# A change to a kernel

A Trainium2 kernel in Tile. Each change is traced through the code before it is run; then its result is given, and at the end why.

## The inputs

From the reference program:

~~~python
D_MODEL = 2048
BATCH = 1
SEQ = 256
DEPTH = 1
HEAD_DIM = 128
N_HEADS = 4
BRANCH_WIDTH = N_HEADS * HEAD_DIM
N_BRANCHES = 4
DIFF_DIM = HEAD_DIM // 2
IDX_HEADS = 16
IDX_DIM = 64
TOPK_MAX = 256
DILATED_CONFIGS = ((128, 1), (512, 4), (2048, 16))
N_BUCKETS = 32
MAX_DISTANCE = 2048
BLOCK_Q = 128
RMS_EPS = 1e-6
N_BIAS_HEADS = 3 * N_HEADS
QKV_COLS = 3 * BRANCH_WIDTH
IN_SIZES = (N_BRANCHES * BRANCH_WIDTH, N_BRANCHES * D_MODEL, QKV_COLS, IDX_HEADS * IDX_DIM,
            IDX_DIM, IDX_HEADS, QKV_COLS, N_HEADS, QKV_COLS, QKV_COLS)
IN_OFFSETS = tuple(int(o) for o in np.cumsum(IN_SIZES)[:-1])
N_IN = int(sum(IN_SIZES))
kernel_name = 'hybrid_dsa_fox_diff_dilated_gated'
_drawn_inputs = setup_inputs
def setup_inputs(seed: int = 0) -> dict:
    key = jax.random.key(seed)
    ks = jax.random.split(key, 13)
    def nrm(k, shape, scale):
        return scale * jax.random.normal(k, shape, jnp.float32)
    return {
        'x': nrm(ks[0], (BATCH, SEQ, D_MODEL), 1.0),
        'norm_w': 1.0 + nrm(ks[1], (DEPTH, D_MODEL), 0.05),
        'w_in': nrm(ks[2], (DEPTH, D_MODEL, N_IN), D_MODEL ** -0.5),
        'fox_b_f': 4.0 + nrm(ks[3], (DEPTH, N_HEADS), 1.0),
        'diff_lq1': nrm(ks[4], (DEPTH, DIFF_DIM), 0.1),
        'diff_lk1': nrm(ks[5], (DEPTH, DIFF_DIM), 0.1),
        'diff_lq2': nrm(ks[6], (DEPTH, DIFF_DIM), 0.1),
        'diff_lk2': nrm(ks[7], (DEPTH, DIFF_DIM), 0.1),
        'diff_subln_w': 1.0 + nrm(ks[8], (DEPTH, HEAD_DIM), 0.05),
        'w_branch': nrm(ks[9], (DEPTH, N_BRANCHES, BRANCH_WIDTH, D_MODEL), BRANCH_WIDTH ** -0.5),
        'w_out': nrm(ks[10], (DEPTH, D_MODEL, D_MODEL), D_MODEL ** -0.5),
        'rel_bias': nrm(ks[11], (N_BUCKETS, N_BIAS_HEADS), 0.5),
        'final_norm_w': 1.0 + nrm(ks[12], (D_MODEL,), 0.05),
    }
def setup_inputs(seed=0):
    import zlib
    import numpy as np
    out = dict(_drawn_inputs(seed))
    spreads = {}
    factors = {'diff_lk1': 7.163, 'diff_lq2': 7.573, 'diff_lk2': 2.886, 'diff_subln_w': 4.313}
    for name, (base, spread) in spreads.items():
        noise = np.random.default_rng([zlib.crc32(name.encode()), seed]).standard_normal(out[name].shape)
        drawn = base * np.exp(spread * noise) if base else spread * noise
        out[name] = jnp.asarray(drawn.astype(out[name].dtype))
    for name, factor in factors.items():
        out[name] = (out[name] * factor).astype(out[name].dtype)
    return out
~~~

## The kernel

This version passes the check below. Parts that the changes do not touch are left out, as marked.

~~~python
import math
from collections import deque
from contextlib import ExitStack
import numpy as np
import concourse.bass as bass
import concourse.tile as tile
from concourse import mybir
from concourse.masks import make_identity
from concourse._compat import with_exitstack
F32 = mybir.dt.float32
F32R = mybir.dt.float32r
AF = mybir.ActivationFunctionType
ALU = mybir.AluOpType
P = 128
S = 256
D = 2048
KC = D // P
NH = 4
IH = 16
NB = 4
EPS = 1e-6
LAMBDA_INIT = 0.8 - 0.6 * math.exp(-0.0)
NEG = -1.0e30
FILL = -1.0e37
# ... lines 25 to 33 stand in the diff
SIZES = (2048, 8192, 1536, 1024, 64, 16, 1536, 4, 1536, 1536)
OFFS = [0]
for _s in SIZES:
    OFFS.append(OFFS[-1] + _s)
(O_Z, O_G, O_DSA, O_IQ, O_IK, O_IW, O_FOX, O_FF, O_DIFF, O_DIL) = OFFS[:10]
NBUCKETS = 32
VLEN = 383
# ... lines 41 to 44 left out
def shape_constants():
    oh = np.zeros((NBUCKETS + 2, VLEN), np.float32)
    for i in range(VLEN):
# ... lines 48 to 52 left out
        mult = int(d <= 128) + int(d % 4 == 0) + int(d % 16 == 0)
        oh[NBUCKETS + 1, i] = math.log(mult) if mult else NEG
# ... lines 55 to 59 left out
class Raw:
    def __init__(self, slot, src, k0, nk, c0, n):
        self.slot, self.src, self.k0, self.nk, self.c0, self.n = slot, src, k0, nk, c0, n
        self.tile = self.then = None
class Unit:
    def __init__(self, raw, mm, post=(), need=(), start=(), pre=(), frees=None, loads=None):
        self.raw, self.k0, self.nk, self.n = raw, raw.k0, raw.nk, raw.n
        self.mm, self.post = mm, list(post)
        self.need, self.start, self.pre = list(need), list(start), list(pre)
# ... lines 69 to 75 stand in the diff
    def lo(self, k):
# ... lines 77 to 83 stand in the diff
    nc = tc.nc
    x = x[0]
    w_in = w_in[0]
    w_out = w_out[0]
    w_branch = w_branch[0]
    out = out[0]
    const = ctx.enter_context(tc.tile_pool(name="const", bufs=1))
    big = ctx.enter_context(tc.tile_pool(name="big", bufs=1))
    wp = ctx.enter_context(tc.tile_pool(name="wp", bufs=3))
    pm = ctx.enter_context(tc.tile_pool(name="pm", bufs=1, space=bass.MemoryType.PSUM))
    pa = ctx.enter_context(tc.tile_pool(name="pa", bufs=4, space=bass.MemoryType.PSUM))
    dram = ctx.enter_context(tc.tile_pool(name="dram", bufs=1, space=bass.MemoryType.DRAM))
    actx = ExitStack()
    at = actx.enter_context(tc.tile_pool(name="at", bufs=1))
# ... lines 98 to 100 left out
    def main_ps(name):
        i = banks.popleft()
        ps = pm.tile([P, 512], F32, name=name, tag=f"pm{i}")
        bank_of[id(ps)] = (i, ps)
        return ps
    def done(*tiles):
        for ps in tiles:
            if id(ps) in bank_of:
                banks.append(bank_of.pop(id(ps))[0])
    def att_ps(name):
        return pa.tile([P, 512], F32, name=name, tag="pa")
    waiting = [deque() for _ in range(SLOTS)]
    def load(r, parts=1, part=None):
        if not part:
            r.tile = wp.tile([P, 2048], F32, name="raw", tag=f"raw{r.slot}", bufs=1)
        step = r.nk // parts
        for i in range(0, r.nk, step) if part is None else (part * step,):
            dst = r.tile[:, i * r.n:(i + step) * r.n].rearrange("p (k n) -> p k n", k=step)
            rows = slice((r.k0 + i) * P, (r.k0 + i + step) * P)
            pieces = r.c0 if isinstance(r.c0, tuple) else ((r.c0, r.n),)
            o = 0
            for c, n in pieces:
                with nc.allow_non_contiguous_dma(reason="a few narrow columns"):
                    nc.sync.dma_start(dst[:, :, o:o + n],
                                      r.src[rows, c:c + n].rearrange("(k p) n -> p k n", p=P))
                o += n
        if r.then:
            r.then()
    def free(raws):
        for r in raws:
            if waiting[r.slot]:
                load(waiting[r.slot].popleft())
    def plus(to, of, op=ALU.add):
        nc.vector.tensor_tensor(to.tile, of.tile, to.tile, op=op)
    def plus_dram(to, of):
# ... lines 136 to 160 stand in the diff
    ones = const.tile([P, P], F32, name="ones")
    nc.vector.memset(ones, 1.0)
    ident = const.tile([P, P], F32, name="ident")
    make_identity(nc, ident)
    mhalf = const.tile([P, 4], F32, name="mhalf")
    nc.gpsimd.memset(mhalf, -0.5)
    tri = const.tile([P, P], F32, name="tri")
    nc.gpsimd.affine_select(out=tri, in_=ones, compare_op=ALU.is_ge, fill=0.0, base=0,
                            pattern=[[1, P]], channel_multiplier=-1)
    def row_bcast(name, src, n):
        t_ = const.tile([P, n], F32, name=name)
        nc.gpsimd.dma_start(t_, bass.AP(tensor=src.tensor, offset=src.offset, ap=[[0, P], [1, n]]))
        return t_
    oh_sb = at.tile([34, VLEN], F32, name="oh_sb", tag="rel", bufs=2)
    nc.gpsimd.dma_start(oh_sb, oh)
    co_sb = const.tile([34, 13], F32, name="co_sb")
    nc.gpsimd.dma_start(co_sb, co)
    nc.gpsimd.dma_start(co_sb[0:32, 0:12], rel_bias)
    bf_sb = row_bcast("bf_sb", fox_b_f, 4)
    lam_in = at.tile([P, 4, 64], F32, name="lam_in", tag="t256", bufs=4)
    for i, s_ in enumerate((lq1, lk1, lq2, lk2)):
        nc.gpsimd.dma_start(lam_in[:, i], bass.AP(tensor=s_.tensor, offset=s_.offset,
                                                  ap=[[0, P], [1, 64]]))
# ... lines 184 to 190 stand in the diff
        nc.sync.dma_start(xs[:, :, sl], x[:, sl].rearrange("(t p) d -> p t d", p=P))
    def prep_x(i):
        tps = {}
        for c in (2 * i, 2 * i + 1):
            tps[c] = att_ps("tp")
            for t in range(2):
                nc.tensor.transpose(tps[c][:, t * P:(t + 1) * P], xs[:, t, c * P:(c + 1) * P], ident)
        for c, tp in tps.items():
            src = tp[:, :S]
            nc.scalar.activation(hT[:, c, 0], src, AF.Copy, scale=nwT[:, c:c + 1])
            nc.vector.scalar_tensor_tensor(hT[:, c, 1], src, nwT[:, c:c + 1],
                                           hT[:, c, 0].bitcast(F32),
                                           op0=ALU.mult, op1=ALU.subtract)
    ssq = const.tile([P, 2], F32, name="ssq")
    rst = const.tile([P, 2], F32, name="rst")
    rst8 = const.tile([P, 2], F32, name="rst8")
    rsth = const.tile([P, 2], F32, name="rsth")
# ... lines 208 to 215 left out
        nc.gpsimd.tensor_scalar(rst8, rst, 0.125, None, op0=ALU.mult)
        nc.gpsimd.tensor_scalar(rsth, rst, HSCALE, None, op0=ALU.mult)
# ... lines 218 to 229 left out
    V = {}
    def toeplitz(dst, h, n):
        nc.gpsimd.dma_start(dst, bass.AP(tensor=vdr.tensor, offset=vdr.offset + h * VLEN,
                                         ap=[[1, P], [VLEN, n], [1, S]]))
# ... lines 234 to 258 left out
    def tok_units(src, c0, act, slots, evict, name, need=(), start=()):
        st = {}
        units = []
        nk = 4 * len(slots)
        for i, slot in enumerate(slots):
            def mm(u, h, k0=4 * i):
                if k0 + h == 0:
                    st["ps"] = [main_ps(name) for _ in range(2)]
# ... lines 267 to 273 left out
    def tok_mm(ps, u, h, act, k0, nk, t, cols=slice(None)):
# ... lines 275 to 278 left out
    def three(ps, act, u, k, first, last, cols=slice(None), on=False):
# ... lines 280 to 283 left out
    def T_hi(ps, u, k0, j, k, m=P):
# ... lines 285 to 287 left out
    def T_lo(ps, u, k0, j, k, m=P):
        nc.tensor.matmul(ps[:m, :S], u.lo(k)[:, j * P:j * P + m], hT[:, k0 + k, 0],
                         start=False, stop=k0 + k == KC - 1)
    def T_units(c0, evict, name, slots, ps_of=main_ps):
        st = {}
        units = []
        for k0 in range(0, KC, 4):
            def mm(u, h, between=None, k0=k0):
                if k0 + h == 0:
                    st["ps"] = [ps_of(name) for _ in range(4)]
                ps = st["ps"]
                for f in (T_hi, T_lo):
                    for k in (2 * h, 2 * h + 1):
                        for j in range(4):
                            f(ps[j], u, k0, j, k)
                        if between is not None:
                            between()
                            between = None
            units.append(Unit(Raw(slots[k0 // 4], w_in, k0, 4, c0, 512), mm))
        units[-1].post += [lambda: evict(st["ps"]), lambda: done(*st["ps"])]
        return units
    def add_halves(dst, ps, scale=None, m=P):
        tmp = at.tile([P, S], F32, name="halves", tag="t256", bufs=4)
        if scale is None:
            nc.scalar.activation(tmp[:m], ps[:m, S:], AF.Copy)
            nc.vector.tensor_tensor(dst, ps[:m, :S], tmp[:m], op=ALU.add)
        else:
# ... lines 315 to 349 stand in the diff
        def plain(k0, two):
            def mm(u, h):
                for t, bank in enumerate(two):
                    new = bank not in st
                    if new:
                        st[bank] = main_ps(name)
                    act = whole(t, k0)
                    for k in (2 * h, 2 * h + 1):
# ... lines 358 to 400 stand in the diff
            self.d1, self.d2 = self.dst()
            nc.scalar.activation(self.d2[:, 0], ps, AF.Copy, scale=self.s2[:, 0:1])
        def u2(self, ps):
            d = self.d2[:, 0]
            nc.vector.scalar_tensor_tensor(d, ps, self.s2[:, 0:1], d, op0=ALU.mult,
                                           op1=ALU.subtract)
        def u3(self, ps):
            nc.scalar.activation(self.d2[:, 1], ps, AF.Copy, scale=self.s2[:, 1:2])
        def c12(self, ps):
            d = self.d2[:, 0]
            nc.vector.scalar_tensor_tensor(d, ps, self.s2[:, 0:1], d, op0=ALU.mult,
                                           op1=ALU.subtract)
        def c22(self, ps):
            d = self.d2[:, 1]
            nc.vector.scalar_tensor_tensor(d, ps, self.s2[:, 1:2], d, op0=ALU.mult,
                                           op1=ALU.subtract)
        def c11(self, ps):
            d = self.d1[:, 0]
            nc.vector.scalar_tensor_tensor(d, ps, self.s1[:, 0:1], d, op0=ALU.mult, op1=ALU.add)
        def c21(self, ps):
            nc.scalar.activation(self.d1[:, 1], ps, AF.Copy, scale=self.s1[:, 1:2])
    class Gate(Tok):
        def c12(self, ps):
            super().c12(ps)
            nc.scalar.activation(self.d2[:, 0], self.d2[:, 0], AF.Sigmoid)
        def c22(self, ps):
            super().c22(ps)
            nc.scalar.activation(self.d2[:, 1], self.d2[:, 1], AF.Sigmoid)
        def c11(self, ps):
            super().c11(ps)
            nc.scalar.activation(self.d1[:, 0], self.d1[:, 0], AF.Sigmoid)
# ... lines 432 to 449 stand in the diff
            for j in range(0, 4, 2):
                tp = att_ps("turn")
                for i in range(2):
                    for t in range(2):
                        nc.tensor.transpose(tp[:, i * S + t * P:i * S + (t + 1) * P],
                                            src[:, t, (j + i) * P:(j + i + 1) * P], ident)
                nc.scalar.activation(dst[:, j0 + j:j0 + j + 2],
                                     tp.rearrange("p (i s) -> p i s", i=2), AF.Copy)
                yield
        def qk_thread():
            V["qk"] = at.tile([P, 8, S], F32, name="qk", tag="qk")
            q_, k_ = V["q_"], V["k_"]
            yield from turn(q_, V["qk"], 0)
            yield from turn(k_, V["qk"], 4)
        def z_thread():
            z_ = V["z_"]
            sg = big.tile([P, 2, 512], F32, name="sg", tag="g", bufs=4)
            nc.scalar.activation(sg, z_, AF.Sigmoid)
            nc.vector.tensor_tensor(z_, z_, sg, op=ALU.mult)
            yield
# ... lines 470 to 482 stand in the diff
    wi = at.tile([P, 2, IH], F32, name="wi")
    fl = at.tile([P, 2, 4], F32, name="fl")
    cumc = at.tile([P, 2, 4], F32, name="cumc")
    ncum = at.tile([4, S], F32, name="ncum")
    ncd = dram.tile([4, S], F32, name="ncd")
    msT = at.tile([P, S], F32, name="msT", tag="t256", bufs=4)
    def misc_mm(u, h):
        if h == 0:
            u.ps = main_ps("ps_misc")
# ... lines 492 to 494 left out
    def misc_thread():
        nc.vector.tensor_tensor(kiT, msT[0:64], rrow[0:64], op=ALU.mult)
        for half in (slice(0, 64), slice(64, 128)):
            nc.scalar.activation(ki_hi[half], kiT, AF.Copy)
# ... lines 499 to 532 left out
    def fox_thread():
        ncb = big.tile([P, 4, S], F32, name="ncb", tag="g", bufs=4)
        nc.gpsimd.dma_start(ncb, bass.AP(tensor=ncd.tensor, offset=ncd.offset,
# ... lines 536 to 538 left out
        for h in range(NH):
            yield
            for t in range(2):
                nc.vector.scalar_tensor_tensor(fox_bias(t, h), ncb[:, h, :(t + 1) * P],
                                               cumc[:, t, h:h + 1], mask[:, BR[t]],
                                               op0=ALU.add, op1=ALU.add)
    def ev_misc(u):
        add_halves(msT[:84], u.ps, m=84)
        done(u.ps)
    V["qi"] = {}
    def ev_iq(ps, i):
# ... lines 550 to 556 stand in the diff
            st = V["qi"][i, e] = big.tile([P, 4, S], F32R, name="qi", tag="g", bufs=4)
            own, other = slice(64 * e, 64 * e + 64), slice(64 - 64 * e, 128 - 64 * e)
            nc.scalar.activation(st[own], qf[own], AF.Copy)
            nc.vector.tensor_tensor(st[other], qf[own], st[own].bitcast(F32), op=ALU.subtract)
    selb = [at.tile([P, S], F32, name=f"sc{t}") for t in range(2)]
    def index_thread(t):
        yield
        n = (t + 1) * P
        sc = selb[t]
        qi = V["qi"]
        for j2 in range(4):
            for e in range(2):
                ps = att_ps("ps_ix")
# ... lines 570 to 597 left out
    SL = (slice(0, 128), slice(128, 384))
    BR = (slice(127, None, -1), slice(None, None, -1))
    def logits(ps, h, lo_p, hi_p):
        qk = V["qk"]
# ... lines 602 to 604 left out
    def softmax(ps, bias_of):
# ... lines 606 to 608 left out
        for t in range(2):
            b1, b2 = bias_of(t)
            src = ps[:, SL[t]]
            if b2 is not None:
                nc.vector.tensor_tensor(lg[:, SL[t]], src, b2, op=ALU.add)
                src = lg[:, SL[t]]
# ... lines 615 to 646 left out
        for _ in range(2 * h):
            yield
        ps = att_ps("lps")
# ... lines 650 to 668 left out
    def diff_thread(b, h):
        if h == 0:
            V["yT"] = big.tile([P, 4, 2, S], F32R, name="yT", tag="y")
        for _ in range(2 * h):
# ... lines 673 to 697 left out
        on = at.tile([P, S], F32, name="on", tag="t256", bufs=4)
# ... lines 699 to 705 left out
        for t in range(2):
            nc.vector.tensor_scalar(on[:, t * P:(t + 1) * P], o[:, t * P:(t + 1) * P],
                                    ms[:, t:t + 1], 1.0 - LAMBDA_INIT,
                                    op0=ALU.mult, op1=ALU.mult)
        yield
        yield
        ot = att_ps("otd")
        for t in range(2):
            nc.tensor.transpose(ot[:, t * P:(t + 1) * P], on[:, t * P:(t + 1) * P], ident)
        yield from put_y(h, ot[:, :S], scale=sub_sb[:, 0:1])
    V["g"] = {}
    def gate_units(b, i):
        def dst():
            for n in (2 * i, 2 * i + 1):
# ... lines 720 to 774 stand in the diff
        nc.vector.tensor_tensor(xf[:, t, sl], ps, xf[:, t, sl], op=ALU.add)
        sq = V["mg"].tile([P, 512], F32, name="sq", tag="sq", bufs=2)
        nc.scalar.activation(sq[:, :n], xf[:, t, sl], AF.Square, accum_out=fs[:, t, i:i + 1])
        if scale:
            nc.gpsimd.tensor_tensor(xf[:, t, sl], xf[:, t, sl], fw[:, sl], op=ALU.mult)
    def partial(t):
        part = V["mg"].tile([P, 1], F32, name="part", tag="part", bufs=2)
        nc.vector.reduce_sum(part, V["fs"][:, t, :3 + t], axis=mybir.AxisListType.X)
        nc.vector.tensor_scalar(part, part, 1.0 / D, EPS, op0=ALU.mult, op1=ALU.add)
        return part
    def final(t, n, part):
        xf, fs, fw = V["xf"], V["fs"], V["fw"]
        rs = V["mg"].tile([P, 1], F32, name="rs", tag="rs", bufs=2)
        nc.vector.tensor_scalar(rs, fs[:, t, 3 + t:4 + t], 1.0 / D, part[:, 0:1],
                                op0=ALU.mult, op1=ALU.add)
        nc.gpsimd.tensor_tensor(rs, rs, mhalf[:, 0:1], op=ALU.pow)
        cuts = [0, 512, 1024, 1536, D] if n == 512 else [0, 256, 896, 1408, D]
        for i in range(4):
            sl = slice(cuts[i], cuts[i + 1])
            if i == 3:
# ... lines 795 to 797 left out
                end = slice(D - n, D)
                nc.vector.scalar_tensor_tensor(xf[:, t, end], xf[:, t, end], rs, fw[:, end],
                                               op0=ALU.mult, op1=ALU.mult)
            elif i == 1:
                nc.scalar.activation(xf[:, t, sl], xf[:, t, sl], AF.Copy, scale=rs)
            else:
                nc.vector.tensor_scalar(xf[:, t, sl], xf[:, t, sl], rs, None, op0=ALU.mult)
            nc.sync.dma_start(out[t * P:(t + 1) * P, sl], xf[:, t, sl])
    def m_act(k):
        return V["mT"][:, k, 0], V["mT"][:, k, 1]
    class Out:
        def add(self, ps, t, c, op=ALU.add):
            d = V["xf"][:, t, c * 512:(c + 1) * 512]
            if op is ALU.add:
                nc.vector.tensor_tensor(d, d, ps, op=op)
            else:
                nc.vector.tensor_tensor(d, d, ps, op=ALU.subtract)
        def p1(self, ps):
# ... lines 816 to 821 stand in the diff
            self.add(ps, 1, 1, ALU.subtract)
        def c12(self, ps):
            out_col(ps, 0, 512, 512, 1)
        def c22(self, ps):
            out_col(ps, 1, 512, 512, 1)
        def c11(self, ps):
# ... lines 828 to 835 stand in the diff
                for t in range(2):
                    out_col(ps[t], t, n * 512, 512, n)
            return tok_units(w_out, n * 512, m_act, slots, ev, "ps_o")
        st = []
        def mm(u, h):
            if u.k0 + h == 0:
                V["ps"] = [main_ps("ps_o") for _ in range(3)]
            tok_mm(V["ps"][0], u, h, m_act, u.k0, KC, 0)
            if h:
                st.append(u)
            if len(st) == 4:
                part = partial(0)
                out_col(V["ps"][0], 0, 1536, 512, 3, scale=False)
                final(0, 512, part)
                for i in range(2):
                    for v_ in st:
                        for h_ in range(2):
                            tok_mm(V["ps"][1 + i][:, :S], v_, h_, m_act, v_.k0, KC, 1,
                                   slice(i * S, (i + 1) * S))
                    if i == 1:
                        part = partial(1)
                    out_col(V["ps"][1 + i][:, :S], 1, 1536 + i * S, S, 3 + i, scale=i == 0)
                final(1, S, part)
        units = [Unit(Raw(slots[i], w_out, 4 * i, 4, n * 512, 512), mm) for i in range(4)]
        units[-1].keep = True
        return units
    def att_threads(b, fn):
        return [(f"att{b}", (lambda h=h: fn(b, h))) for h in range(NH)]
    misc = Unit(Raw(3, w_in, 0, KC, ((O_IK, 80), (O_FF, 4)), 84), misc_mm,
                start=[("index", misc_thread), ("const", const_thread)])
    misc.post.append(lambda: ev_misc(misc))
# ... lines 867 to 873 stand in the diff
        units += qkvz_units(b, off, scale, att_threads(b, fn))
        for i in range(2):
            units += gate_units(b, i)
        for n in range(4):
            units += branch_units(b, n)
        if b == 0:
            units[-1].start.append(("fox", fox_thread))
        elif b < 3:
# ... lines 882 to 891 stand in the diff
            nc.tensor.matmul(warm[:, :P], ones, ones, start=True, stop=True)
    load_x(0)
    load(units[0].raw, 4, 0)
    load(units[0].raw, 4, 1)
    load_x(1)
    load(units[0].raw, 2, 1)
    for p_ in range(2, 8):
        load_x(p_)
        load(units[p_ // 2].raw, 2, p_ % 2)
    for u in units[4:]:
# ... lines 902 to 907 stand in the diff
    nc.vector.tensor_copy(nwT, nwp[:, :16])
    prep_x(0)
    split(units[0], 0, parts=2, part=0)
    split(units[0], 0, parts=2, part=1)
    spin(WARM2)
    active = []
    def begin(u):
        for s_ in u.start:
            name, f = s_ if isinstance(s_, tuple) else ("", s_)
            active.append((name, f()))
    def run_threads(only=None):
        for item in list(active):
# ... lines 920 to 925 left out
    for p_ in range(2 * RAMP):
# ... lines 927 to 929 left out
        q_ = p_ + 1
        def ahead():
            if q_ == 1:
                prep_x(1)
            split(units[q_ // 2], q_ % 2)
        if p_ == 0:
            units[0].mm(units[0], 0, between=ahead)
        else:
            ahead()
            units[i].mm(units[i], p_ % 2)
        if p_ % 2:
            for f in units[i].post:
# ... lines 942 to 969 stand in the diff
        since += u.cost
        if since >= PACE:
            since = 0
            run_threads()
        begin(u)
    while active:
        run_threads()
    actx.close()
_INS = ['x', 'norm_w', 'w_in', 'fox_b_f', 'diff_lq1', 'diff_lk1', 'diff_lq2', 'diff_lk2',
        'diff_subln_w', 'w_branch', 'w_out', 'rel_bias', 'final_norm_w']
def kernel(**inputs):
    import concourse.bacc as _bacc
    from concourse.bass_utils import run_bass_kernel_spmd as _run
# ... lines 983 to 987 left out
    for name, a in given:
        a = np.ascontiguousarray(a)
        arrays[f"in_{name}_dram"] = a
        args.append(nc.dram_tensor(f"in_{name}_dram", a.shape, mybir.dt.from_np(a.dtype),
                                   kind="ExternalInput").ap())
    args.append(nc.dram_tensor("out_0_dram", (1, S, D), F32, kind="ExternalOutput").ap())
# ... lines 994 to 997 left out
~~~

## The check

Each version is built for the chip and then run in the instruction-level simulator with its race detector on. The run must end, and the outputs must be finite and agree with the reference within bounds. A version can fail by a data race, a semaphore race, a deadlock, NaN or inf, wrong values, a read of memory that it has not written, or a refusal by the build. The simulator fills memory that was never written with NaN and refuses most reads of bytes that still belong to an earlier tile. Tile gives a tile its slot at its first write; tiles of one tag take their slots in the order in which the code first writes them, while other ready work may be reordered; a deadlock over slots is found when the kernel is built.

## Change 1, to the kernel above

~~~diff
--- before.py
+++ after.py
@@ -25,9 +25,10 @@
 MARK = -3.0e38
 TOPK = 64
 HSCALE = P ** -0.5
-HALVES = 6
+HI = 8
+LO = 6
 PACE = 20
-SLOTS = 5
+SLOTS = 6
 WARM = 6
 WARM2 = 4
 RAMP = 6
@@ -69,7 +70,7 @@
         self.after = []
         self.frees = [raw] if frees is None else list(frees)
         self.loads = [raw] if loads is None else list(loads)
-        self.parts = [None, None]
+        self.parts = [[None, None], [None, None]]
         self.cost = 24
     def hi(self, k):
         return self.part(k, 0)
@@ -77,7 +78,7 @@
         return self.part(k, 1)
     def part(self, k, i):
         half = self.nk // 2
-        return self.parts[k // half][i][:, k % half * self.n:(k % half + 1) * self.n]
+        return self.parts[i][k // half][:, k % half * self.n:(k % half + 1) * self.n]
 @with_exitstack
 def body(ctx: ExitStack, tc, x, norm_w, w_in, fox_b_f, lq1, lk1, lq2, lk2, subln_w,
          w_branch, w_out, rel_bias, final_w, oh, co, out):
@@ -136,25 +137,38 @@
         nc.gpsimd.dma_start(to.tile.rearrange("p (k n) -> p k n", k=of.nk),
                             of.src[of.k0 * P:(of.k0 + of.nk) * P, of.c0:of.c0 + of.n]
                             .rearrange("(k p) n -> p k n", p=P), accum_op=ALU.add)
-    def split(u, h, hi=None, lo=None, parts=1, part=None):
+    def split_hi(u, h, kept=None, parts=1, part=None):
         n_ = u.nk // 2 * u.n
         if not part:
-            if hi is None:
-                hi = wp.tile([P, 1024], F32R, name="whi", tag="whi", bufs=HALVES)
-                lo = wp.tile([P, 1024], F32R, name="wlo", tag="wlo", bufs=HALVES)
-            u.parts[h] = (hi[:, :n_], lo[:, :n_])
-        hi, lo = u.parts[h]
+            if kept is None:
+                u.parts[0][h] = wp.tile([P, 1024], F32R, name="whi", tag="whi", bufs=HI)[:, :n_]
+            else:
+                u.parts[0][h] = kept[:, 2 * h, :n_]
         raw = u.raw.tile[:, h * n_:(h + 1) * n_]
         step = n_ // parts
         for i in range(parts) if part is None else (part,):
             s_ = slice(i * step, (i + 1) * step)
-            nc.scalar.activation(hi[:, s_], raw[:, s_], AF.Copy)
-            nc.vector.tensor_tensor(lo[:, s_], raw[:, s_], hi[:, s_].bitcast(F32),
-                                    op=ALU.subtract)
+            nc.scalar.activation(u.parts[0][h][:, s_], raw[:, s_], AF.Copy)
+    def split_lo(u, h, kept=None, parts=1, part=None):
+        n_ = u.nk // 2 * u.n
+        if not part:
+            if kept is None:
+                u.parts[1][h] = wp.tile([P, 1024], F32R, name="wlo", tag="wlo", bufs=LO)[:, :n_]
+            else:
+                u.parts[1][h] = kept[:, 2 * h + 1, :n_]
+        raw = u.raw.tile[:, h * n_:(h + 1) * n_]
+        step = n_ // parts
+        for i in range(parts) if part is None else (part,):
+            s_ = slice(i * step, (i + 1) * step)
+            nc.vector.tensor_tensor(u.parts[1][h][:, s_], raw[:, s_],
+                                    u.parts[0][h][:, s_].bitcast(F32), op=ALU.subtract)
         if h == 1:
             for f in u.after:
                 f()
             free(u.frees)
+    def split(u, h, parts=1, part=None):
+        split_hi(u, h, None, parts, part)
+        split_lo(u, h, None, parts, part)
     nw = const.tile([16, P], F32, name="nw")
     nc.scalar.dma_start(nw, norm_w.rearrange("o (c p) -> (o c) p", p=P))
     nc.scalar.preload_act_table_set("sigmoid_and_others")
@@ -184,7 +198,7 @@
     sub_sb = const.tile([P, 1], F32, name="sub_sb")
     nc.gpsimd.dma_start(sub_sb, subln_w.rearrange("o p -> p o"))
     hT = big.tile([P, KC, 2, S], F32R, name="hT", tag="r1")
-    xs = big.tile([P, 2, D], F32, name="xs", tag="m")
+    xs = big.tile([P, 2, D], F32, name="xs", tag="sf")
     nwT = const.tile([P, 16], F32, name="nwT")
     def load_x(i):
         sl = slice(i * 256, (i + 1) * 256)
@@ -315,35 +329,38 @@
             nc.scalar.activation(tmp[:m], ps[:m, S:], AF.Copy, scale=scale)
             nc.vector.scalar_tensor_tensor(dst, ps[:m, :S], scale, tmp[:m],
                                            op0=ALU.mult, op1=ALU.add)
-    def act_forms(T, pool, tag):
+    def act_forms(T, k0, room):
         V["sf"] = big.tile([P, 2, 8, 2, P], F32R, name="sf", tag="sf")
-        a = pool.tile([P, 2, 8, P], F32, name="asum", tag=tag)
-        for t in range(2):
-            c = T[:, 0:8, :, t * P:(t + 1) * P].bitcast(F32)
-            nc.vector.tensor_tensor(a[:, t], c[:, :, 0], c[:, :, 1], op=ALU.add)
-        yield
-        a11, a12, a21, a22 = a[:, 0, 0:4], a[:, 0, 4:8], a[:, 1, 0:4], a[:, 1, 4:8]
+        a = room()
+        for t in range(2):
+            c = T[:, k0:k0 + 8, :, t * P:(t + 1) * P].bitcast(F32)
+            nc.vector.tensor_tensor(a[t], c[:, :, 0], c[:, :, 1], op=ALU.add)
+        yield
+        a11, a12, a21, a22 = a[0][:, 0:4], a[0][:, 4:8], a[1][:, 0:4], a[1][:, 4:8]
         nc.vector.tensor_tensor(a22, a21, a22, op=ALU.subtract)
         nc.vector.tensor_tensor(a21, a11, a21, op=ALU.subtract)
         nc.vector.tensor_tensor(a11, a22, a11, op=ALU.subtract)
         nc.vector.tensor_tensor(a12, a11, a12, op=ALU.add)
         for t in range(2):
-            nc.scalar.activation(V["sf"][:, t, :, 0], a[:, t], AF.Copy)
-            nc.vector.tensor_tensor(V["sf"][:, t, :, 1], a[:, t],
+            nc.scalar.activation(V["sf"][:, t, :, 0], a[t], AF.Copy)
+            nc.vector.tensor_tensor(V["sf"][:, t, :, 1], a[t],
                                     V["sf"][:, t, :, 0].bitcast(F32), op=ALU.subtract)
-    def seven(src, c1, c2, base, ev, name, need=((), (), (), ()), start=()):
+    def seven(src, c1, c2, base, ev, name, need={}, start=(), late=False):
         st = {}
-        B11, B12 = Raw(0, src, 0, 4, c1, 512), Raw(1, src, 0, 4, c2, 512)
-        B21, B22 = Raw(3, src, 4, 4, c1, 512), Raw(2, src, 4, 4, c2, 512)
+        s0, p0 = (8, 0) if late else (0, 8)
+        B11, B12 = Raw(0, src, s0, 4, c1, 512), Raw(1, src, s0, 4, c2, 512)
+        B21, B22 = Raw(3, src, s0 + 4, 4, c1, 512), Raw(2, src, s0 + 4, 4, c2, 512)
         def whole(half, k0):
             t = slice(half * P, (half + 1) * P)
             return lambda k: (base()[:, k0 + k, 0, t], base()[:, k0 + k, 1, t])
+        def product_ps(bank):
+            return att_ps(name) if bank == "V" else main_ps(name)
         def form(half, k0):
             return lambda k: (V["sf"][:, half, k0 + k, 0], V["sf"][:, half, k0 + k, 1])
         def product(bank, act, first=False):
             def mm(u, h):
                 if first and h == 0:
-                    st[bank] = main_ps(name)
+                    st[bank] = product_ps(bank)
                 for k in (2 * h, 2 * h + 1):
                     three(st[bank], act(k), u, k, first and k == 0, k == 3, on=True)
             return mm
@@ -358,43 +375,45 @@
                         three(st[bank], act(k), u, k, new and k == 2 * h, k == 3, on=True)
             return mm
         def c(k0, c0, two):
-            return Unit(Raw(4, src, k0, 4, c0, 512), plain(k0, two))
+            return Unit(Raw(4 + k0 // 4 % 2, src, k0, 4, c0, 512), plain(k0, two))
         def read(f, bank, last=False):
             def g():
                 f(st[bank])
                 if last:
                     done(st[bank])
             return g
-        u5 = Unit(B12, product("W", form(1, 4), True), loads=[B12, B11, B22, B21], frees=[],
-                  post=[read(ev.p5, "W")], need=need[0])
-        u1 = Unit(B11, product("Y", whole(0, 0), True), loads=[], frees=[],
-                  post=[read(ev.p1, "Y")])
-        u3 = Unit(B22, product("Z", form(0, 4), True), loads=[], frees=[])
-        c2a = c(8, c2, "ZW")
-        c2a.need += need[1]
-        u6 = Unit(B12, product("Y", form(0, 0)), loads=[], frees=[], post=[read(ev.u2, "Y")])
-        c2b = c(12, c2, "ZW")
-        c2b.need += need[2]
+        def unit(what, raw, mm, post=(), frees=(), loads=(), pre=()):
+            u = Unit(raw, mm, frees=frees, loads=loads, post=post, pre=pre, need=need.get(what, ()))
+            u.cost = 12
+            return u
+        u5 = unit("P5", B12, product("V" if late else "W", form(1, 4), True),
+                  [read(ev.p5, "V" if late else "W")], loads=[B12, B11, B22, B21],
+                  pre=[lambda: plus(B12, B11)])
+        u1 = unit("P1", B11, product("Y", whole(0, s0), True), [read(ev.p1, "Y")])
+        u3 = unit("P3", B22, product("Z", form(0, 4), not late))
+        u6 = unit("P6", B12, product("Y", form(0, 0)), [read(ev.u2, "Y")],
+                  pre=[lambda: plus(B12, B22), lambda: free([B22])])
+        u7 = unit("P7", B11, product("Y", form(1, 0)), [read(ev.u3, "Y")], frees=[B11],
+                  pre=[lambda: plus(B11, B12, ALU.subtract)])
+        u2 = unit("P2", B21, product("X", whole(0, s0 + 4), True))
+        u2.after += [lambda: plus(B21, B12)] + ([] if late else [lambda: free([B12])])
+        u4 = unit("P4", B21, product("Y", whole(1, s0 + 4)), frees=[B21])
+        c2a, c2b = c(p0, c2, "ZW"), c(p0 + 4, c2, "ZW")
+        c1a, c1b = c(p0, c1, "XY"), c(p0 + 4, c1, "XY")
+        c2a.need += need.get("c2a", ())
+        c1b.need += need.get("c1b", ())
+        c1b.post += [read(ev.c11, "X", True), read(ev.c21, "Y", True)]
+        c1b.start += start
+        if late:
+            u6.after += [lambda: free([B12])]
+            u7.post += [read(ev.c12, "Z", True), read(ev.c22, "W", True)]
+            return [c2a, c2b, u1, u5, u3, u2, u6, u7, c1a, u4, c1b]
         c2b.post += [read(ev.c12, "Z", True)]
-        u7 = Unit(B11, product("Y", form(1, 0)), loads=[], post=[read(ev.u3, "Y")])
-        u2 = Unit(B21, product("X", whole(0, 4), True), loads=[], frees=[],
-                  post=[read(ev.c22, "W", True)])
-        c1a = c(8, c1, "XY")
-        u4 = Unit(B21, product("Y", whole(1, 4)), loads=[])
-        u4.pre += [lambda: plus(B21, B12), lambda: free([B12])]
-        c1b = c(12, c1, "XY")
-        c1b.post += [read(ev.c11, "X", True), read(ev.c21, "Y", True), ev.end]
-        c1b.start += start
-        c1b.need += need[3]
-        u5.pre += [lambda: plus(B12, B11)]
-        u6.pre += [lambda: plus(B12, B22), lambda: free([B22])]
-        u7.pre += [lambda: plus(B11, B12, ALU.subtract)]
-        for u in (u1, u5, u3, u6, u7, u2, u4):
-            u.cost = 12
+        u2.post += [read(ev.c22, "W", True)]
         return [u5, u1, u3, c2a, u6, c2b, u7, u2, c1a, u4, c1b]
     class Tok:
-        def __init__(self, dst, s1, s2, end):
-            self.dst, self.s1, self.s2, self.end = dst, s1, s2, end
+        def __init__(self, dst, s1, s2):
+            self.dst, self.s1, self.s2 = dst, s1, s2
         def p1(self, ps):
             nc.scalar.activation(self.d1[:, 0], ps, AF.Copy, scale=self.s1[:, 0:1])
         def p5(self, ps):
@@ -432,18 +451,17 @@
         def c21(self, ps):
             nc.scalar.activation(self.d1[:, 1], ps, AF.Sigmoid, scale=self.s1[:, 1:2])
     def qkvz_units(b, off, scale, start):
-        def two(names):
+        def tok():
+            return big.tile([P, 2, 512], F32, name="tok", tag="g", bufs=4)
+        def dst_qk():
             if b == 0:
-                if "tok" not in V:
-                    V["tok"] = big.tile([P, 4, 2, 512], F32, name="tok", tag="m")
-                return V["tok"][:, names == "zv"], V["tok"][:, 2 + (names == "zv")]
-            return [big.tile([P, 2, 512], F32, name="tok", tag="g", bufs=4) for _ in range(2)]
-        def dst_qk():
-            V["q_"], V["k_"] = d = two("qk")
-            return d
+                both = big.tile([P, 2, 2, 512], F32, name="tok2", tag="y")
+                V["q_"], V["k_"] = both[:, 0], both[:, 1]
+            else:
+                V["q_"], V["k_"] = tok(), tok()
+            return V["q_"], V["k_"]
         def dst_zv():
-            V["z_"] = two("zv")[0] if b == 0 else big.tile([P, 2, 512], F32, name="tok", tag="g",
-                                                           bufs=4)
+            V["z_"] = tok()
             V["v"] = at.tile([P, 2, 512], F32, name="v", tag="v")
             return V["z_"], V["v"]
         def turn(src, dst, j0):
@@ -470,13 +488,11 @@
             yield
             V["sz"] = at.tile([P, 4, S], F32, name="sz", tag="sz")
             yield from turn(z_, V["sz"], 0)
-        def end():
-            pass
         sc = rsth if scale == HSCALE else rst8
-        return (seven(w_in, off, off + 512, lambda: hT, Tok(dst_qk, sc, rst, end), "ps_qk",
-                      need=(["forms"], [], [], []), start=[("qk", qk_thread)])
-                + seven(w_in, O_Z + b * 512, off + 1024, lambda: hT, Tok(dst_zv, rst, rst, end),
-                        "ps_zv", need=([], [], [], ["qk", "index", "fox", "const"]), start=[z_thread] + start))
+        return (seven(w_in, off, off + 512, lambda: hT, Tok(dst_qk, sc, rst), "ps_qk",
+                      need={"P5": ["forms", "stack"]}, start=[("qk", qk_thread)])
+                + seven(w_in, O_Z + b * 512, off + 1024, lambda: hT, Tok(dst_zv, rst, rst),
+                        "ps_zv", need={"c1b": ["qk", "index", "fox", "const"]}, start=[z_thread] + start))
     ki_hi = at.tile([P, S], F32R, name="ki_hi")
     ki_lo = at.tile([P, S], F32R, name="ki_lo")
     kiT = at.tile([64, S], F32, name="kiT", tag="t256", bufs=4)
@@ -550,7 +566,7 @@
         qf = big.tile([P, 4, S], F32, name="qf", tag="y")
         for j in range(4):
             add_halves(qf[:, j], ps[j])
-        active.append(("", stack_thread(qf, i)))
+        active.append(("stack", stack_thread(qf, i)))
     def stack_thread(qf, i):
         for e in range(2):
             yield
@@ -720,55 +736,64 @@
                 V["g"][n] = big.tile([P, 2, 512], F32, name="g", tag="g", bufs=4)
             return V["g"][2 * i], V["g"][2 * i + 1]
         c = O_G + b * D + 2 * i * 512
-        return seven(w_in, c, c + 512, lambda: hT, Gate(dst, rst, rst, lambda: None), "ps_g")
+        return seven(w_in, c, c + 512, lambda: hT, Gate(dst, rst, rst), "ps_g")
+    md = [dram.tile([P, 1024], F32, name=f"md{n}") for n in range(4)]
+    def load_m(n):
+        V["m"][n] = V["mg"].tile([P, 1024], F32, name="mp", tag="mp", bufs=2)
+        nc.gpsimd.dma_start(V["m"][n], md[n])
+    V["m"] = {}
     def merge_thread(n):
-        if n != 1:
-            yield
         if n == 0:
             V["mT"] = big.tile([P, KC, 2, S], F32R, name="mT", tag="r1")
         mT = V["mT"]
-        m = V["m"]
+        g = V["g"][n]
+        gf = g.rearrange("p t c -> p (t c)")
+        nc.vector.tensor_tensor(gf, gf, V["m"][n], op=ALU.add)
+        if n < 2:
+            load_m(n + 2)
+        yield
         for i2 in range(2):
-            if i2 and n > 1:
-                yield
             tp = att_ps("mtp2")
             for i in range(2):
                 for t in range(2):
                     nc.tensor.transpose(tp[:, i * S + t * P:i * S + (t + 1) * P],
-                                        m[:, n, t, (2 * i2 + i) * P:(2 * i2 + i + 1) * P], ident)
+                                        g[:, t, (2 * i2 + i) * P:(2 * i2 + i + 1) * P], ident)
             c = 4 * n + 2 * i2
             src = tp.rearrange("p (i s) -> p i s", i=2)
             nc.scalar.activation(mT[:, c:c + 2, 0], src, AF.Copy)
             nc.vector.tensor_tensor(mT[:, c:c + 2, 1], src, mT[:, c:c + 2, 0].bitcast(F32),
                                     op=ALU.subtract)
-        if n == 1:
-            yield from act_forms(mT, V["mg"], "asum")
+        if n == 3:
+            yield
+            yield from act_forms(mT, 8, lambda: [
+                big.tile([P, 8, P], F32, name="asum", tag="g", bufs=4) for _ in range(2)])
     def branch_units(b, n):
         def ev(ps):
-            if b == 0 and n == 0:
-                V["m"] = big.tile([P, 4, 2, 512], F32, name="m", tag="m")
-            m, g = V["m"], V["g"][n]
+            g = V["g"][n]
             for t in range(2):
-                if b == 0:
-                    nc.vector.tensor_tensor(m[:, n, t], ps[t], g[:, t], op=ALU.mult)
-                else:
-                    nc.vector.tensor_tensor(g[:, t], ps[t], g[:, t], op=ALU.mult)
-                    nc.vector.tensor_tensor(m[:, n, t], m[:, n, t], g[:, t], op=ALU.add)
+                nc.vector.tensor_tensor(g[:, t], ps[t], g[:, t], op=ALU.mult)
+            if b < 3:
+                nc.gpsimd.dma_start(md[n], g.rearrange("p t c -> p (t c)"),
+                                    accum_op=ALU.add if b else ALU.bypass)
+            elif n == 0:
+                for i in range(2):
+                    load_m(i)
         return tok_units(w_branch[b], n * 512, lambda k: (V["yT"][:, k, 0], V["yT"][:, k, 1]),
-                         (0, 2, 4, 3)[n:n + 1], ev,
+                         (0, 2, 4, 5)[n:n + 1], ev,
                          "ps_b", need=[f"att{b}"] if n == 0 else [],
                          start=[(f"merge{n}", lambda: merge_thread(n))] if b == 3 else [])
     def open_final():
         actx.close()
         mg = ctx.enter_context(tc.tile_pool(name="mg", bufs=1))
         V["mg"] = mg
-        xf = V["xf"] = mg.tile([P, 2, D], F32, name="xf")
-        for t in range(2):
-            nc.gpsimd.dma_start(xf[:, t], x[t * P:(t + 1) * P])
-        fw = V["fw"] = mg.tile([P, D], F32, name="fw")
-        nc.gpsimd.dma_start(fw, bass.AP(tensor=final_w.tensor, offset=final_w.offset,
-                                        ap=[[0, P], [1, D]]))
+        V["xf"] = mg.tile([P, 2, D], F32, name="xf")
+        V["fw"] = mg.tile([P, D], F32, name="fw")
         V["fs"] = mg.tile([P, 2, 5], F32, name="fs")
+    def load_final():
+        for t in range(2):
+            nc.gpsimd.dma_start(V["xf"][:, t], x[t * P:(t + 1) * P])
+        nc.gpsimd.dma_start(V["fw"], bass.AP(tensor=final_w.tensor, offset=final_w.offset,
+                                             ap=[[0, P], [1, D]]))
     def out_col(ps, t, c0, n, i, scale=True):
         xf, fw, fs = V["xf"], V["fw"], V["fs"]
         sl = slice(c0, c0 + n)
@@ -816,6 +841,7 @@
             self.add(ps, 0, 0)
         def p5(self, ps):
             self.add(ps, 0, 1)
+            self.add(ps, 1, 1)
         def u2(self, ps):
             self.add(ps, 0, 1, ALU.subtract)
         def u3(self, ps):
@@ -828,8 +854,6 @@
             out_col(ps, 0, 0, 512, 0)
         def c21(self, ps):
             out_col(ps, 1, 0, 512, 0)
-        def end(self):
-            pass
     def out_units(n, slots):
         if n == 2:
             def ev(ps):
@@ -867,7 +891,11 @@
     units = T_units(O_IQ, lambda ps: ev_iq(ps, 0), "ps_iq", (0, 1, 2, 3))
     units[3].start += [rms_thread]
     units += T_units(O_IQ + 512, lambda ps: ev_iq(ps, 1), "ps_iq", (4, 0, 1, 2), ps_of=att_ps)
-    units[4].start += [("forms", lambda: act_forms(hT, at, "qk"))]
+    def room_h():
+        a = at.tile([P, 2, 8, P], F32, name="asum", tag="qk")
+        return a[:, 0], a[:, 1]
+    units[4].start += [("forms", lambda: act_forms(
+        hT, 0, room_h))]
     units += [misc]
     for b, off, scale, fn in ((0, O_DSA, HSCALE, head_thread), (1, O_FOX, HSCALE, head_thread),
                               (2, O_DIFF, 0.125, diff_thread), (3, O_DIL, HSCALE, head_thread)):
@@ -882,10 +910,11 @@
             units[-1].post.append(lambda b=b: new_bias(4 * b))
     last_gate = len(units) - 5
     units[last_gate + 1].post.insert(0, open_final)
-    units += seven(w_out, 0, 512, lambda: V["mT"], Out(), "ps_o",
-                   need=(["merge0", "merge1"], ["merge2"], ["merge3"], []))
-    units += out_units(2, (0, 2, 1, 4))
-    units += out_units(3, (3, 0, 2, 1))
+    units[last_gate + 1].post.append(load_final)
+    units += seven(w_out, 0, 512, lambda: V["mT"], Out(), "ps_o", late=True,
+                   need={"c2a": ["merge0", "merge1"], "P1": ["merge2"], "P5": ["merge3"]})
+    units += out_units(2, (4, 5, 0, 2))
+    units += out_units(3, (1, 3, 4, 5))
     warm = att_ps("warm")
     def spin(n):
         for _ in range(n):
@@ -902,6 +931,7 @@
         for r in u.loads:
             waiting[r.slot].append(r)
     load(waiting[4].popleft())
+    load(waiting[5].popleft())
     spin(WARM)
     nwp = att_ps("nwp")
     nc.tensor.transpose(nwp[:, :16], nw, ident[:16, :16])
@@ -942,28 +972,35 @@
                 f()
             run_threads()
             begin(units[i])
-    def half(q):
+    def kept(u):
+        if not getattr(u, "keep", False):
+            return None
+        if "kept" not in V:
+            V["kept"] = big.tile([P, 4, 1024], F32R, name="kept", tag="sf")
+        return V["kept"]
+    def high(q):
         i, h = divmod(q, 2)
-        if i >= len(units):
-            return
-        if getattr(units[i], "keep", False):
-            if h == 0:
-                V["kept"] = big.tile([P, 4, 1024], F32R, name="kept", tag="m")
-            split(units[i], h, V["kept"][:, 2 * h], V["kept"][:, 2 * h + 1])
-        else:
-            split(units[i], h)
+        if i < len(units):
+            split_hi(units[i], h, kept(units[i]))
         if h and i + 2 < len(units):
             for f in units[i + 2].pre:
                 f()
-    for q in range(2 * RAMP + 1, 2 * RAMP + HALVES - 1):
-        half(q)
+    def low(q):
+        i, h = divmod(q, 2)
+        if i < len(units):
+            split_lo(units[i], h, kept(units[i]))
+    for q in range(2 * RAMP + 1, 2 * RAMP + HI - 1):
+        high(q)
+        if q < 2 * RAMP + LO - 1:
+            low(q)
     since = 0
     for i in range(RAMP, len(units)):
         u = units[i]
         while any(a[0] in u.need for a in active):
             run_threads(u.need)
         for h in range(2):
-            half(2 * i + h + HALVES - 1)
+            low(2 * i + h + LO - 1)
+            high(2 * i + h + HI - 1)
             u.mm(u, h)
         for f in u.post:
             f()
~~~

### Trace

1. Hunks in order.
- Constants: `HALVES` becomes `HI = 8`, `LO = 6`; `SLOTS = 6`.
- `parts` is indexed `[i][half]`.
- `split` becomes `split_hi`/`split_lo` (tags `whi`, `wlo`).
- `xs` moves from tag `m` to `sf`.
- `act_forms` takes `k0` and `room`.
- `seven` gains `late`, a `V` bank from `att_ps`, and slots 4/5 for plain parts.
- For b=0, `tok2` goes to tag `y` and `z_` to `g`.
- `stack` becomes a named thread.
- Branch sums move to DRAM tiles `md`, read back through `mp`.
- `Out.p5` adds a second block, `kept` moves to `sf`, and the loop runs `low` then `high`.

2. Space. A `[P, 2048]` F32 raw slot adds 8192 bytes, and two more `whi` add 2*4096 = 8192. Tag `m` (16384) disappears. `sf` is 2*8*2*128*4 = 16384; `xs` is 2*2048*4 = 16384; `kept` is 4*1024*4 = 16384. `tok2` is 8192, as is `yT`. In `mg`, `mp` with two buffers (8192) replaces `asum` (8192). Net growth is zero.

3. Pipeline count. The start loop runs q = 13..18 for `high` and 13..16 for `low`. At i=6, h=0 come low(17), high(19); at h=1, low(18), high(20). No gap. mm of half s needs high(s) and low(s), both issued earlier. Live halves are at most 8 and 6. The last group keeps three units, 6 halves of each kind, plus `kept`; six `wlo` suffice exactly.

4. Does `high` ever touch a Raw not yet loaded? low(2i+1) frees at step 2i-4, and high(2i') runs at 2i'-7, so the same slot needs i' >= i+2. From c1b (relative 10, slot 5): `out_units(2, (4, 5, 0, 2))` uses slot 4 at 11 (c1a was 8) and slot 5 at 12. Branches use 0,2,4,5 at 11..14, then late c2a has slot 4 at 15 (branch at 13) and c2b slot 5 at 16 (branch at 14). All hold. First slot 5 load: `load(waiting[5].popleft())`. Start-up P5 is unit 9; its `pre` follows high(15), after slot 1 was freed at low(13) and slot 0 at low(11).

5. Do in-place sums destroy data that a lagging `low` needs? Early order is P5 0, P1 1, P3 2, c2a 3, P6 4, c2b 5, P7 6, P2 7, c1a 8, P4 9. The P6 `pre` runs after high(5), at a step where low(3) is done, so P5's lows 0,1 precede `plus(B12, B22)`. The P7 `pre` runs after high(9); P1's lows 2,3 are done. B21 changes in `u2.after` at low(15), step 10, and P4's high(18) is step 11. Late: P5 is 3 and P6 is 6, `pre` after high(9) at step 2; low(7) is issued first in that same step. `u2.after` at low(11) sees B12 already including B22, and B12 is freed at low(13). Values are intact.

6. `free([B22])` in P6's `pre` is issued before P3's lows 4,5 read B22. Can the new slot-2 load overwrite it? `u.raw.tile` still names the old tile, and its release depends on all accessors, the later vector reads included. So the load waits. Do those reads wait on the load? They need `whi` of P3 and a `wlo` slot released by earlier matmuls, none of which uses the new slot-2 tile. No cycle follows, only a delay.

7. Late PSUM. c2a opens Z and W; P1 opens Y; P5 takes V from `pa`; P3 is `first=not late`, so it accumulates into Z; P2 opens X. Four main banks are used, and Z,W are closed after P7. P5 no longer sits in W, so C22 lacks it; `self.add(ps, 1, 1)` in `p5` restores it. P6's read adjusts (0,1), P7's read (1,1), both before c12 and c22, which follow `ev.u3` in the post list. `u7.post +=` keeps that order.

8. Late operands. `c(p0)` with p0=0 reads mT chunks 0..7, covered by merge0 and merge1. P1 reads 8..11 (merge2). Forms of 8..15 come from merge3, needed at P5. `asum` takes two `g` slots after g0 and g1 have been transposed; each is 4096 bytes, like `g`. The new `sf` tile follows the gates' last form matmuls. `kept` is created at high(36) relative, step 29, long after P7's matmuls at 14,15.

9. `md`: b=0 writes with `ALU.bypass`, b=1,2 add from GpSimd, and b=3 reads into `mp`. Each read follows its writer through Tile's dependencies, so accumulates are not overlapped, which the Trainium skill's DMA page requires to be waited for. `open_final` is inserted before `ev`, so `V["mg"]` exists at `load_m(0)`. merge0 loads 2 and merge1 loads 3, before their own readers. The issuing engine may accumulate.

10. b=0 buffers. `tok2` on `y` follows `qf`; P5 now waits for `stack`, so all readers of `qf` are traced. `z_` wants a `g` slot while four `qi` tiles may still be live, the index thread being required only at zv c1b. Could that lock? The index matmuls use `qi`, `ki` and `pa` banks as operands, not `z_` or zv's Y bank, and those that read the first two `qi` tiles are written before `z_`'s first write. Index-thread lines are partly left out; no printed edge returns to `z_`.

11. `xs` under `sf`: the first `sf` write comes from the forms thread, started at unit 4, after the transposes of all chunks. The `rms_thread` lines are left out, but it starts at unit 3 and release covers its reads.

12. Nothing printed yields wrong data. The riskiest accesses are P3's low reads after `free([B22])`, closed by release depending on every accessor, and `z_` in `g` against `qi`. A slot deadlock is the residual risk; the forecast is that the version passes.

Verdict before the run: it passes the check (chance of passing: 77 in 100).

### Result

The version passed the check. It also gave the right result on a Trainium2 chip.

## Why change 1 passed

A near version deadlocked:

~~~text
DeadlockException: Deadlock detected!
Tile tok2_753 (needed by I-754, InstActivation from kernel.py::421) is waiting for a slot of tag 'y' of pool 'big' (bufs=1); all of that tag's slots are held by qf_666.
Tile raw_824 (needed by I-825, InstDMACopy from kernel.py::125) is waiting for a slot of tag 'raw5' of pool 'wp' (bufs=1); all of that tag's slots are held by raw_155.
If the tiles on a line above must be live at the same time, raise bufs= for their tag or give some of them another tag.
  line 1031, in kernel: with tile.TileContext(nc) as tc:
~~~

From that version to this one:

~~~diff
--- before.py
+++ after.py
@@ -491,5 +491,5 @@
         sc = rsth if scale == HSCALE else rst8
         return (seven(w_in, off, off + 512, lambda: hT, Tok(dst_qk, sc, rst), "ps_qk",
-                      need={"P5": ["forms"]}, start=[("qk", qk_thread)])
+                      need={"P5": ["forms", "stack"]}, start=[("qk", qk_thread)])
                 + seven(w_in, O_Z + b * 512, off + 1024, lambda: hT, Tok(dst_zv, rst, rst),
                         "ps_zv", need={"c1b": ["qk", "index", "fox", "const"]}, start=[z_thread] + start))
@@ -567,5 +567,5 @@
         for j in range(4):
             add_halves(qf[:, j], ps[j])
-        active.append(("", stack_thread(qf, i)))
+        active.append(("stack", stack_thread(qf, i)))
     def stack_thread(qf, i):
         for e in range(2):
~~~

The easiest place to break is tag `y` of pool `big`, which has one slot. In branch 0, `tok2` now asks for that slot. Its predecessor there is `qf`, whose readers are written late, inside `stack_thread`, one piece per `yield`.

The passing kernel names the thread "stack" in `active.append(("stack", stack_thread(qf, i)))` and lists it in `need={"P5": ["forms", "stack"]}`. The loop `while any(a[0] in u.need for a in active)` then runs every remaining piece before P5's matmuls and before `ev.p5`, which first writes `tok2`. All readers of `qf` thus precede the request for its slot.

The near version named the thread "" and P5 needed only "forms", so the eviction could be written with reads of `qf` still to come. Its message says `tok2_753`, needed by an InstActivation, waits for tag `y`, held by `qf_666`. The `raw5` line, where `raw_824` waits on `raw_155`, is likely a consequence: later work stalls behind the blocked eviction. The message does not print why the remaining readers of `qf` could not be scheduled first.

The rule comes from the message (a tile waits while all slots of its tag are held) and from the code's own ordering. The build stopped there, so that version never reached a chip.

The trace in hindsight. The forecast was right. Step 10 decided it: "P5 now waits for `stack`, so all readers of `qf` are traced" is the protection that the near version lacked. Step 12 named other accesses as the riskiest. Step 10's closing of `z_` against the `qi` tiles rested partly on left-out index-thread lines; the pass settles that no slot deadlock arises there. It likewise settles step 6's doubt about the slot-2 load written ahead of P3's low reads, and step 11's about the unprinted part of `rms_thread`.

To carry over. When a change moves a tile onto a single-slot tag whose previous tile is read by a lazily run thread, check that all of that thread's reads are written before the new tile's first write, as here, where the unit which first writes the new tile names that thread in its `need` list and the thread carries that name.
